# A change to a kernel

A Trainium2 kernel in raw Bass. Each change is traced through the code before it is run; then its result is given, and at the end why.

## The inputs

From the reference program:

~~~python
D_MODEL = 2048
BATCH = 1
SEQ = 256
DEPTH = 1
CHUNK = 64
Q_BLOCK = 128
D_MIX = D_MODEL
HGRN_WIDTH = D_MIX // 2
HGRN_DK = 128
HGRN_HEADS = HGRN_WIDTH // HGRN_DK
HGRN_DV = HGRN_WIDTH // HGRN_HEADS
FOX_WIDTH = D_MIX - HGRN_WIDTH
FOX_HEAD_DIM = 128
FOX_HEADS = FOX_WIDTH // FOX_HEAD_DIM
D_FF = ((8 * D_MODEL // 3 + 255) // 256) * 256
CONV_WIDTH = 3
EPS = 1e-6
FOX_GATE_BIAS_OFFSET = 2.0
IN_SIZES = (HGRN_HEADS * HGRN_DK, HGRN_HEADS * HGRN_DK, HGRN_WIDTH, HGRN_WIDTH,
            FOX_WIDTH, FOX_WIDTH, FOX_WIDTH, FOX_HEADS)
D_IN = sum(IN_SIZES)
DEPTH_2 = 2
N_MEM = 256
N_A_LAYERS = DEPTH_2 // 2
N_B_LAYERS = DEPTH_2 - N_A_LAYERS
HEAD_DIM = 128
MIX_WIDTH = D_MODEL
MEM_HEADS = 4
MEM_WIDTH = MEM_HEADS * HEAD_DIM
BRANCH_WIDTH = MIX_WIDTH - MEM_WIDTH
POOL_WINDOWS = (2, 4, 8, 16)
N_POOL_GROUPS = len(POOL_WINDOWS)
POOL_GROUP = BRANCH_WIDTH // N_POOL_GROUPS
MOBA_HEADS = BRANCH_WIDTH // HEAD_DIM
MOBA_BLOCK = 256
MOBA_TOPK = 3
Q_CHUNK = 64
def setup_inputs(seed=0):
    out = dict(first_inputs(seed))
    for name, value in second_inputs(seed + 1).items():
        if name != "x":
            out[name + "_2"] = value
    return out
def setup_inputs(seed=0):
    import zlib
    import numpy as np
    out = dict(_drawn_inputs(seed))
    spreads = {}
    factors = {'norm1_gain': 2.711,
     'hgrn_norm_gain': 6.517,
     'fox_gate_bias': 3.856,
     'norm2_gain': 4.063,
     'ffn_conv_b': 6.037,
     'final_norm_gain': 2.738,
     'mem_2': 3.74,
     'w_mem_kv_2': 3.602,
     'pool_scale_2': 8.0}
    for name, (base, spread) in spreads.items():
        noise = np.random.default_rng([zlib.crc32(name.encode()), seed]).standard_normal(out[name].shape)
        drawn = base * np.exp(spread * noise) if base else spread * noise
        out[name] = __import__('jax').numpy.asarray(drawn.astype(out[name].dtype))
    for name, factor in factors.items():
        out[name] = (out[name] * factor).astype(out[name].dtype)
    return out
~~~

## The kernel

This version passes the check below. Parts that the changes do not touch are left out, as marked.

~~~python
import concourse.bass as bass
from concourse import mybir
from contextlib import ExitStack
F32 = mybir.dt.float32
F32R = mybir.dt.float32r
BF16 = mybir.dt.bfloat16
U32 = mybir.dt.uint32
ALU = mybir.AluOpType
ACT = mybir.ActivationFunctionType
AX = mybir.AxisListType
P = 128
TOK = 256
TT = TOK // P
D = 2048
KT = D // P
HG = 1024
HH = HG // P
# ... lines 18 to 20 left out
FB = DFF // P
# ... lines 22 to 25 left out
PG = 3
WINDOWS = (2, 4, 8, 16)
PAD = 16
EPS = 1e-6
# ... lines 30 to 33 left out
SLOT = 2048
RAWS = 4
# ... lines 36 to 40 left out
        self.source, self.mats, self.form, self.rhs = source, mats, form, rhs
        self.tile0, self.chunk0 = first
        self.end = (self.tile0 + chunks * tpc, self.chunk0 + chunks)
def program(nc, A):
    ctx = ExitStack()
    with ctx:
        def sb(name, shape, dt=F32):
            return ctx.enter_context(nc.sbuf_tensor(name, shape, dt))
        def sem(name):
            return ctx.enter_context(nc.semaphore(name))
        ident = sb("ident", [P, P])
# ... lines 52 to 54 left out
        rowsel = sb("rowsel", [P, 6])
        headsel = sb("headsel", [P, HH])
        plainsel = sb("plainsel", [P, 2])
# ... lines 58 to 60 left out
        colv = sb("colv", [P, 321])
        convp = sb("convp", [P, FB, 4])
        epsr = sb("epsr", [P, 1])
# ... lines 64 to 66 left out
        lb = sb("lb", [P, HH])
        omlb = sb("omlb", [P, HH])
        lbt = sb("lbt", [P, 4, HH])
# ... lines 70 to 74 left out
        ssq = sb("ssq", [P, TT, 4])
        ssum = sb("ssum", [P, TT])
        nrs = sb("nrs", [P, 4, TT])
        nnm = sb("nnm", [P, TT])
# ... lines 79 to 85 stand in the diff
        K = 1024
        def at(name, kib, shape, dt=F32):
            return nc.alloc_sbuf_tensor_at(name, shape, dt, offset=base + int(kib * K))
        raw = at("raw", 0, [P, RAWS, SLOT])
        hl_ring = at("hl_ring", 32, [P, RINGS, 2, SLOT], F32R)
        hi, lo = hl_ring[:, :, 0, :], hl_ring[:, :, 1, :]
        xt = at("xt", 96, [P, TT, D])
        ahl = at("ahl", 112, [P, KT, 2, TOK], F32R)
# ... lines 94 to 100 stand in the diff
        memh, meml = memhl[:, :, 0, :], memhl[:, :, 1, :]
        normx = at("normx", 80, [P, TT, D])
        rowbuf = at("rowbuf", 176, [P, 2, D])
        ytmp = at("ytmp", 192, [P, 2, 512])
# ... lines 105 to 107 left out
        vrows = at("vrows", 192, [P, 3, P])
# ... lines 109 to 112 left out
        fwhi = at("fwhi", 176, [P, KT, P], F32R)
        fwlo = at("fwlo", 184, [P, KT, P], F32R)
# ... lines 115 to 123 left out
        def blocks(t, n=8):
            return t.rearrange("p (b t) -> p b t", t=TOK)
# ... lines 126 to 130 left out
        G = ctx.enter_context(nc.psum_tensor("G", [P, 4, 512], F32))
        SB = ctx.enter_context(nc.psum_tensor("SB", [P, 2, 512], F32))
        TB = ctx.enter_context(nc.psum_tensor("TB", [P, 512], F32))
        OB = ctx.enter_context(nc.psum_tensor("OB", [P, 512], F32))
        XP = [SB[:, 0, :], SB[:, 1, :], TB[:, :], OB[:, :]]
        memop = nc.dram_tensor("memop_scratch", (P, KT * 2 * TOK), F32R, kind="Internal").ap()
        memkv = nc.dram_tensor("memkv_scratch", (2, P, SLOT), F32, kind="Internal").ap()
        raw_loaded = [sem(f"raw_loaded{s}") for s in range(RAWS)]
        hi_ready, lo_ready, tile_used = sem("hi_ready"), sem("lo_ready"), sem("tile_used")
# ... lines 140 to 153 stand in the diff
        mem_saved, mem_back, row_loaded, res_seq = (sem("mem_saved"), sem("mem_back"), sem("row_loaded"), sem("res_seq"))
        fw_loaded, fb_loaded, fw_hi, fw_lo = sem("fw_loaded"), sem("fb_loaded"), sem("fw_hi"), sem("fw_lo")
        fg_done, fg_seq, fg_act, fw_zero = sem("fg_done"), sem("fg_seq"), sem("fg_act"), sem("fw_zero")
        sel_seq, gate_seq, fg_bias = sem("sel_seq"), sem("gate_seq"), sem("fg_bias")
        f_hi, f_lo, g_silu = sem("f_hi"), sem("f_lo"), sem("g_silu")
# ... lines 159 to 161 left out
        r_sq, r_stat, r_ln, r_rstd, r_seq, r_hi, r_lo = (sem("r_sq"), sem("r_stat"), sem("r_ln"), sem("r_rstd"),
                                                  sem("r_seq"), sem("r_hi"), sem("r_lo"))
        conv_c, conv_1, conv_2, conv_s, h_hi, h_lo = (
            sem("conv_c"), sem("conv_1"), sem("conv_2"), sem("conv_s"), sem("h_hi"), sem("h_lo"))
        s_sc, s_mx, s_exp, s_inv, s_p, s_t, s_tc, s_o, s_tmp = (
            sem("s_scores"), sem("s_max"), sem("s_exp"), sem("s_inv"), sem("s_probs"), sem("s_probsT"),
            sem("s_probsT_sb"), sem("s_out"), sem("s_out_sb"))
# ... lines 169 to 181 left out
        def std(w, col):
            v = kview(w)
            def source(c, t):
                return v[:, t * 8:t * 8 + 8, col + c * 256:col + (c + 1) * 256]
            return source
        def ffn_source(half):
            vg, vu = kview(A["w_ffn_gate"]), kview(A["w_ffn_up"])
            def source(c, t):
                n0 = half * HB * P + (c // 2) * 256
                return (vu if c % 2 else vg)[:, t * 8:t * 8 + 8, n0:n0 + 256]
# ... lines 192 to 194 left out
            def source(c, t):
                k = half * HB + 4 * t
                return v[:, k:k + min(4, HB - 4 * t), c * 512:(c + 1) * 512]
# ... lines 198 to 206 left out
            def source(c, t):
                return v[:, 4 * turn[t]:4 * turn[t] + 4, col + c * 512:col + (c + 1) * 512]
# ... lines 209 to 217 left out
        phases, tiles = {}, []
        at_ = [(0, 0)]
        def add(name, chunks, source, rhs, form="A", tpc=2, size=SLOT, mats=std_mats):
            p = phases[name] = Phase(name, chunks, tpc, size, source, mats, form, rhs, at_[0])
            at_[0] = p.end
            tiles.extend((p, c, t) for c in range(chunks) for t in range(tpc))
        def pairs(hl):
            return lambda k: hl[:, k, :, :]
        def mixed(k):
            return ahl[:, k, :, :] if k < HH else fox_span[:, :, k - HH, :]
        def gathered(k):
            if k >= BB:
# ... lines 230 to 236 stand in the diff
        add("in_fk", 4, std(A["w_in"], 5 * HG), act_ops)
        add("in_fq", 4, std(A["w_in"], 4 * HG), act_ops)
# ... lines 239 to 244 stand in the diff
            add(f"down{half}", 4, down_source(half), h_ops, form="F", tpc=6, size=(SLOT,) * 5 + (SLOT // 2,), mats=down_mats)
        add("mem_k1", 2, std(A["w_mem_kv"][1], 0), act_ops)
        add("in0", 4, std(A["w_in_2"][0], 2 * BR), second_ops)
        add("in0_branch", 6, std(A["w_in_2"][0], 0), second_ops)
# ... lines 249 to 258 left out
        order = list(phases.values())
# ... lines 260 to 271 left out
        def split(eng, act, n):
            if n >= len(tiles):
                return
            size, r, s = tile_size(tiles[n][0], tiles[n][2]), n % RAWS, n % RINGS
            if act:
                eng.wait_ge(raw_loaded[r], (n // RAWS + 1) * 16)
                if n >= RINGS:
                    eng.wait_ge(tile_used, n - RINGS + 1)
                eng.activation(hi[:, s, 0:size], raw[:, r, 0:size], ACT.Copy).then_inc(hi_ready, 1)
            else:
                eng.wait_ge(hi_ready, n + 1)
                eng.tensor_tensor(lo[:, s, 0:size], raw[:, r, 0:size], hi[:, s, 0:size].bitcast(F32),
                                  ALU.subtract).then_inc(lo_ready, 1)
        def cut_phase(eng, act, name, evict, between=None):
            p = phases[name]
            for c in range(p.chunks):
                for t in range(p.tpc):
                    m = c * p.tpc + t
                    split(eng, act, p.tile0 + m + 2)
                    if between is not None:
                        between(m)
# ... lines 293 to 299 stand in the diff
                order = [(mats[b], q) for q in range(len(mats[0][1])) for b in (0, 1)]
# ... lines 301 to 306 stand in the diff
                    eng.matmul(G[:, 2 * pair + b, :], hi[:, s, w], p.rhs(k), start=first and q == 0, stop=False)
                for (b, ks, width, col, first, final), q in order[g:g + 2]:
                    kt, k = ks[q]
                    w = slice(kt * width + col, kt * width + col + P)
# ... lines 311 to 317 stand in the diff
                pair = (p.chunk0 + c) % 2
                for t in range(p.tpc):
# ... lines 320 to 328 left out
                    if t == 0 and p.chunk0 + c >= 2:
                        eng.wait_ge(pair_free[pair], (p.chunk0 + c) // 2)
                    if name.startswith("down") and c == 0:
# ... lines 332 to 338 stand in the diff
                            st, sp = first and q == 0, final and q == len(ks) - 1
                            if p.form == "N":
                                w = slice(kt * width + col, kt * width + col + P)
                                out = G[:, 2 * pair + b // 2, b % 2 * TOK:(b % 2 + 1) * TOK]
                                eng.matmul(out, hi[:, s, w], xhl(k)[:, 0, :], start=st, stop=False)
                                eng.matmul(out, hi[:, s, w], xhl(k)[:, 1, :], start=False, stop=False)
                                last = eng.matmul(out, lo[:, s, w], xhl(k)[:, 0, :], start=False, stop=sp)
# ... lines 346 to 388 left out
        def copy_evict(eng, name, block0, blk=ablk):
# ... lines 390 to 401 left out
        def residual_evict(eng, name, alpha=None, ready=None, stats=False):
            p = phases[name]
            def evict(c):
                chunk_wait(eng, p, c)
                if c == 0 and ready is not None:
                    eng.wait_ge(x_res, ready)
                x = xt[:, :, c * 512:(c + 1) * 512]
                g = 2 * pair_of(p, c)
                if alpha is None:
                    left(eng.tensor_tensor(x, x, G[:, g:g + 2, :], ALU.add), p, c)
                else:
                    left(eng.scalar_tensor_tensor(x, x, alpha, G[:, g:g + 2, :], ALU.mult, ALU.add), p, c)
                if stats:
                    left_wait(eng, p, c)
                    for t in range(TT):
                        eng.bn_stats(lnst[:, t, c, :], x[:, t, :]).then_inc(t_bn, 1)
            return evict
# ... lines 419 to 422 left out
        GAINS = (0, 16, 32, 48)
        HIGHER, LOWER = (ah, ah, o2h, o2h), (al, al, o2l, o2l)
        def squares_evict(eng, name):
            p = phases[name]
            def evict(c):
                left_wait(eng, p, c)
                w = slice(c * 512, (c + 1) * 512)
                for t in range(TT):
                    ins = eng.activation(normx[:, t, w], xt[:, t, w], ACT.Square, accum_out=ssq[:, t, c:c + 1])
# ... lines 432 to 440 stand in the diff
            if u < 3:
# ... lines 442 to 448 stand in the diff
                eng.bn_aggr(lnmv[:, t, :], lnst[:, t, :, :].rearrange("p c s -> p (c s)")).then_inc(t_agg, 1)
            eng.wait_ge(t_agg, first + 2)
        def dve_scale(eng, u):
            if u in (1, 2):
                eng.wait_ge(t_sq, 4 * u)
                eng.tensor_reduce(ssum[:, :], ssq[:, :, :], AX.X, ALU.add).then_inc(t_sum, 1)
# ... lines 455 to 461 stand in the diff
            for t in range(TT):
                if u < 3:
                    ins = eng.tensor_scalar(normx[:, t, :], xt[:, t, :], nrs[:, u, t:t + 1], None, ALU.mult)
                else:
# ... lines 466 to 483 stand in the diff
                    eng.wait_ge(t_y, g + 1)
                    eng.activation(HIGHER[u][:, 2 * g:2 * g + 2, :], blocks(ytmp[:, g % 2, :]), ACT.Copy).then_inc(t_hi, 1)
                    continue
                eng.wait_ge(t_t, 8 * u + g + 1)
                for b in range(2):
                    k = 2 * g + b
                    ins = eng.activation(HIGHER[u][:, k, :], XP[g % 4][:, b * 256:(b + 1) * 256], ACT.Identity,
                                         scale=colv[:, GAINS[u] + k:GAINS[u] + k + 1])
                ins.then_inc(t_hi, 1)
        def dve_turn(eng, u, first):
# ... lines 494 to 533 left out
        FR = 6 * HH
# ... lines 535 to 539 left out
        def pe_heads(eng, H, first=0, end=None):
# ... lines 541 to 580 left out
        def act_heads(eng, H, first=0, end=None):
# ... lines 582 to 601 left out
        def dve_heads(eng, H, first=0, end=None):
# ... lines 603 to 663 left out
        state = [T0[:, 1280 + 384 * b:1664 + 384 * b].rearrange("p (a b) -> p a b", a=3) for b in range(2)]
        QD, KE, GS, OUT = rflat[:, 0, :], rflat[:, 1, :], rflat[:, 3, :], rflat[:, 0, :]
# ... lines 666 to 684 stand in the diff
                q, t = i % 4, i // 4
                sp.dma_start(A["result"][t * P:(t + 1) * P, q * 512:(q + 1) * 512], tok_res(q)[:, t, :]).then_inc(out_stored, 16)
            sp.wait_ge(out_stored, 8 * 16)
        @block.gpsimd
        def _(pool):
            count = [0]
            def link(ins):
# ... lines 692 to 704 stand in the diff
                src = v.rearrange("a (r p) -> (a r) p", p=P)
                pool.dma_start(vrows[r0:r0 + n, tile, :], src).then_inc(vec_loaded, 16)
            link(pool.memset(meanw[:, :], 1.0 / D))
# ... lines 708 to 724 left out
            pool.affine_select(out=rowsel[:, :], in_=rowsel[:, :], compare_op=ALU.is_ge, fill=0.0, base=HH - 1,
                               pattern=[[HH, 6]], channel_multiplier=-1).then_inc(sel_seq, 1)
            for j in range(6):
                pool.dma_start(fbias[j * HH:(j + 1) * HH, :], A["fox_bias"].rearrange("a h -> h a")).then_inc(fb_loaded, 16)
            pool.dma_start(fwraw[:, :, :], A["w_in"][:, 7 * HG:7 * HG + HH].rearrange("(t p) n -> p t n", p=P))\
                .then_inc(fw_loaded, 16)
            pool.wait_ge(vec_t, 1)
            pool.memset(fwhi[:, :, :].bitcast(F32), 0.0).then_inc(fw_zero, 1)
            pool.memset(fwlo[:, :, :].bitcast(F32), 0.0).then_inc(fw_zero, 1)
            def store(l, half):
                pool.dma_start(memkv[l][:, half * 1024:(half + 1) * 1024], stage[:, half * 1024:(half + 1) * 1024])\
# ... lines 736 to 749 stand in the diff
            bring_back(ahl)
            pool.wait_ge(tile_used, phases["down1"].end[0])
            pool.dma_start(rowbuf[:, 0, :], A["final"][0:1, :].broadcast_to([P, D])).then_inc(row_loaded, 16)
            phase_over(pool, "mem_k1")
            store(1, 0)
            pool.wait_ge(stored, 32)
            pool.wait_ge(t_lo, 24)
            pool.dma_start(memA, memkv[0]).then_inc(reloaded, 16)
            pool.wait_ge(tile_used, phases["pool"].end[0])
# ... lines 759 to 766 left out
            pool.wait_ge(stored, 64)
            pool.wait_ge(t_lo, 32)
            pool.dma_start(memB, memkv[1]).then_inc(reloaded, 16)
            pool.wait_ge(s_o, 28)
            for v, row in enumerate(("ln_g", "ln_b")):
                pool.dma_start(lnrow[:, v, :], A[row][1:2, :].broadcast_to([P, D])).then_inc(rows_loaded, 16)
            pool.wait_ge(rows_loaded, 32)
# ... lines 774 to 811 stand in the diff
                pe.matmul(TB[:, :], fwhi[:, k, :], ahl[:, k, :, :], start=k == 0, stop=False)
                last = pe.matmul(TB[:, 0:TOK], fwlo[:, k, :], ah[:, k, :], start=False, stop=k == KT - 1)
            last.then_inc(fg_done, 1)
# ... lines 815 to 876 left out
                    pe_heads(pe, fox, 4 + m, 5 + m)
            pe_phase(pe, "in_fk", between=beside_fk)
# ... lines 879 to 892 stand in the diff
                if m == 0:
                    pe.wait_ge(reloaded, 16)
# ... lines 895 to 897 left out
            pe_phase(pe, "in0_branch", between=beside_branch)
# ... lines 899 to 905 stand in the diff
            pe_phase(pe, "in1")
# ... lines 907 to 922 left out
            pe_phase(pe, "in1_q", between=beside_q)
            pe_phase(pe, "in1_gate", between=beside_gate)
            pe_phase(pe, "out1", halves=(((b_lo, 1),), ((b_lo, 2),), ((b_lo, 3),), ((b_lo, 5),)))
# ... lines 926 to 963 stand in the diff
                    act.activation(rflat[:, 1, :], rflat[:, 1, :], ACT.Sigmoid).then_inc(g_sig, 1)
# ... lines 965 to 967 left out
                if m == 5:
                    act.wait_ge(g_seq, 10)
                    act.activation(T0, B, ACT.Exp).then_inc(g_act, 1)
# ... lines 971 to 1021 left out
            def beside_g(m):
# ... lines 1023 to 1029 left out
                if m == 6:
                    silu_g(2)
                    act.wait_ge(s_tmp, HH)
                    act.activation(fox_hi[:, 4:8, :], ablk[:, 36:40, :], ACT.Copy).then_inc(f_hi, 1)
# ... lines 1034 to 1039 left out
            act.wait_ge(tile_used, phases["in_g"].end[0])
            for b in range(4):
                if b == 2:
# ... lines 1043 to 1050 stand in the diff
                def evict(c):
                    i, n = c // 2, c // 2 + b0
                    if c % 2 == 0:
                        act.wait_ge(gate_sum, n + 1)
                        for b in range(2):
                            f = 2 * n + b
                            act.activation(cbuf[:, b, :], gsum[:, b, :], ACT.Identity, scale=convp[:, f, 2:3],
                                           bias=convp[:, f, 3:4]).then_inc(conv_c, 1)
                    else:
                        act.wait_ge(conv_2, n + 1)
                        act.activation(sbuf_[:, :, :], cbuf[:, :, :], ACT.Silu).then_inc(conv_s, 1)
# ... lines 1062 to 1067 stand in the diff
            act_rstd(act, 2)
            cut_phase(act, True, "mem_k1", no_evict, between=turns(2))
            cut_phase(act, True, "in0", no_evict)
# ... lines 1071 to 1149 left out
        def _(dve):
            counts = {}
            def link(sm, ins):
                key = sm.name
                counts[key] = counts.get(key, 0) + 1
                ins.then_inc(sm, 1)
                dve.wait_ge(sm, counts[key])
            def kv_evict(name):
                p = phases[name]
                def evict(c):
                    chunk_wait(dve, p, c)
                    if name == "mem_k1":
                        dve.wait_ge(stored, 16)
# ... lines 1163 to 1217 stand in the diff
                    dve.wait_ge(g_sig, 1)
                    for h in range(HH):
                        f = head(rflat[:, 1, :], h)
                        ins = dve.tensor_scalar(f, f, omlb[:, h:h + 1], lb[:, h:h + 1], ALU.mult, ALU.add)
                    ins.then_inc(g_seq, 1)
# ... lines 1223 to 1229 stand in the diff
                                               ALU.mult, ALU.add).then_inc(g_seq, 1)
            def beside_i(m):
                if m == 0:
                    dve.wait_ge(fg_done, 1)
                    dve.wait_ge(fb_loaded, 96)
                    dve.tensor_scalar(fx, TB[0:FR, 0:TOK], fbias[0:FR, 0:1], None, ALU.add).then_inc(fg_bias, 1)
                    dve.wait_ge(fg_bias, 1)
                    dve.tensor_tensor(fx, fx, TB[0:FR, TOK:2 * TOK], ALU.add).then_inc(fg_seq, 1)
# ... lines 1238 to 1324 left out
            def beside_g(m):
# ... lines 1326 to 1333 left out
                if m == 7:
                    dve.wait_ge(f_hi, 2)
                    dve.tensor_tensor(fox_lo[:, 4:8, :], ablk[:, 36:40, :], fox_hi[:, 4:8, :].bitcast(F32),
                                      ALU.subtract).then_inc(f_lo, 1)
# ... lines 1338 to 1344 left out
            lower(0)
            gated(3)
# ... lines 1347 to 1354 stand in the diff
                b0 = int(name[-1]) * (HB // 2)
                def evict(c):
                    i, n = c // 2, c // 2 + b0
                    if c % 2 == 0:
# ... lines 1359 to 1366 left out
                        for b in range(2):
                            dve.wait_ge(conv_1, n * 2 + (b + 1))
                            ins = dve.scalar_tensor_tensor(cbuf[:, b, 2:TOK], gsum[:, b, 0:TOK - 2],
                                                           convp[:, 2 * n + b, 0:1],
                                                           cbuf[:, b, 2:TOK], ALU.mult, ALU.add)
                        ins.then_inc(conv_2, 1)
                    else:
# ... lines 1374 to 1378 left out
                        dve.wait_ge(up_mul, n + 1)
                        dve.wait_ge(h_hi, n + 1)
# ... lines 1381 to 1386 stand in the diff
            dve_scale(dve, 2)
            cut_phase(dve, False, "mem_k1", kv_evict("mem_k1"), between=turns(2))
# ... lines 1389 to 1569 left out
~~~

## The check

Each version is built for the chip and then run in the instruction-level simulator with its race detector on. The run must end, and the outputs must be finite and agree with the reference within bounds. A version can fail by a data race, a semaphore race, a deadlock, NaN or inf, wrong values, a read of memory that it has not written, or a refusal by the build. The simulator fills memory that was never written with NaN and refuses most reads of bytes that still belong to an earlier tile.

## Change 1, to the kernel above

~~~diff
--- before.py
+++ after.py
@@ -79,7 +79,6 @@
         lnst = sb("lnst", [P, TT, 4, 6])
         lnmv = sb("lnmv", [P, TT, 2])
         lnrs = sb("lnrs", [P, TT])
-        lnnm = sb("lnnm", [P, TT])
         fwraw = sb("fwraw", [P, KT, HH])
         base = (nc.sbuf_base + 31) // 32 * 32
         ctx.enter_context(nc.sbuf_tensor("fence", [P, 200 * 256], F32))
@@ -94,7 +93,6 @@
         ah, al = ahl[:, :, 0, :], ahl[:, :, 1, :]
         scr = at("scr", 112, [P, 4, SLOT])
         arena = at("arena", 144, [P, 7, SLOT])
-        memtok = at("memtok", 112, [P, TT, D])
         ops2 = at("ops2", 144, [P, KT, 2, TOK], F32R)
         o2h, o2l = ops2[:, :, 0, :], ops2[:, :, 1, :]
         memhl = at("memhl", 144, [P, KT, 2, TOK], F32R)
@@ -140,14 +138,17 @@
         pair_free = [sem("pair_free0"), sem("pair_free1")]
         consts, ident_ready = sem("consts"), sem("ident_ready")
         pool_seq = sem("pool_seq")
-        vec_loaded, x_loaded = sem("vec_loaded"), sem("x_loaded")
-        mem_loaded = [sem(f"mem_loaded{q}") for q in range(4)]
+        vec_loaded = sem("vec_loaded")
+        x_loaded = [sem(f"x_loaded{i}") for i in range(3)]
+        mem_loaded, gain_loaded, gain_t, gain_ready = sem("mem_loaded"), sem("gain_loaded"), sem("gain_t"), sem("gain_ready")
         vec_t, vec_ready = sem("vec_t"), sem("vec_ready")
-        in_t, mem_hi, mem_lo, x_ready = sem("in_t"), sem("mem_hi"), sem("mem_lo"), sem("x_ready")
+        in_t, mem_hi, mem_lo = sem("in_t"), sem("mem_hi"), sem("mem_lo")
+        x_square, x_root, x_rstd, x_sum = sem("x_square"), sem("x_root"), sem("x_rstd"), sem("x_sum")
+        x_scaled, x_rest = sem("x_scaled"), sem("x_rest")
         lb_chain = sem("lb_chain")
         lb_exp = sem("lb_exp")
         stored, reloaded, out_stored = sem("stored"), sem("reloaded"), sem("out_stored")
-        x0_sq, t_sq, t_sum, t_ln, t_rs, t_nm, t_xn = (sem("x0_sq"), sem("t_sq"), sem("t_sum"), sem("t_ln"), sem("t_rs"),
+        t_sq, t_sum, t_ln, t_rs, t_nm, t_xn = (sem("t_sq"), sem("t_sum"), sem("t_ln"), sem("t_rs"),
                                                       sem("t_nm"), sem("t_xn"))
         t_t, t_y, t_hi, t_lo = sem("t_turned"), sem("t_y"), sem("t_hi"), sem("t_lo")
         t_bn, t_agg, x_res = sem("t_bn"), sem("t_agg"), sem("x_res")
@@ -230,7 +231,6 @@
                 return opx[:, k - BB, :, :]
             return opx[:, MH + k, :, :] if k < HH else ops2[:, k, :, :]
         mem_ops, act_ops, h_ops, pool_ops, second_ops = (pairs(memhl), pairs(ahl), pairs(hhl), pairs(phl), pairs(ops2))
-        add("mem_k0", 2, std(A["w_mem_kv"][0], 0), mem_ops)
         add("in_f", 4, std(A["w_in"], HG), act_ops)
         add("in_q", 4, std(A["w_in"], 0), act_ops)
         add("in_i", 2, full_source(A["w_in"], 2 * HG), act_ops, form="F", tpc=4, mats=full_mats)
@@ -239,6 +239,7 @@
         add("in_v", 2, full_source(A["w_in"], 6 * HG), act_ops, form="F", tpc=4, mats=full_mats)
         add("in_g", 4, std(A["w_in"], 3 * HG), act_ops)
         add("out", 4, full_source(A["w_out"], 0, (2, 3, 0, 1)), mixed, form="F", tpc=4, mats=turned_mats)
+        add("mem_k0", 2, std(A["w_mem_kv"][0], 0), mem_ops)
         add("mem_v0", 1, full_source(A["w_mem_kv"][0], 512), mem_ops, form="F", tpc=4, mats=full_mats)
         for half in range(2):
             add(f"ffn{half}", HB, ffn_source(half), act_ops)
@@ -293,7 +294,7 @@
                 evict(c)
         def no_evict(c):
             pass
-        def alternate(eng, p, pair, s, c, t):
+        def alternate(eng, p, pair, s, c, t, hook=None):
             mats = p.mats(c, t)
             last = None
             if len(mats) == 2:
@@ -301,6 +302,8 @@
             else:
                 order = [(mats[0], q) for q in range(len(mats[0][1]))]
             for g in range(0, len(order), 2):
+                if hook is not None:
+                    hook(g // 2)
                 for (b, ks, width, col, first, final), q in order[g:g + 2]:
                     kt, k = ks[q]
                     w = slice(kt * width + col, kt * width + col + P)
@@ -311,7 +314,7 @@
                     last = eng.matmul(G[:, 2 * pair + b, 0:TOK], lo[:, s, w], p.rhs(k)[:, 0, :], start=False,
                                       stop=final and q == len(ks) - 1)
             return last
-        def pe_phase(eng, name, between=None, halves=None):
+        def pe_phase(eng, name, between=None, halves=None, hook=None):
             p = phases[name]
             xhl = p.rhs
             for c in range(p.chunks - (name == "out1")):
@@ -332,7 +335,7 @@
                         eng.wait_ge(h_lo, HB // 2 * int(name[-1]) + min(2 * t + 2, HB // 2))
                     last = None
                     if p.form == "A":
-                        last = alternate(eng, p, pair, s, c, t)
+                        last = alternate(eng, p, pair, s, c, t, hook if m == 0 else None)
                     for b, ks, width, col, first, final in p.mats(c, t) if p.form != "A" else ():
                         bank = 2 * pair + b
                         for q, (kt, k) in enumerate(ks):
@@ -432,9 +435,7 @@
                 ins.then_inc(t_sq, 1)
             return evict
         def act_rstd(eng, u):
-            if u == 0:
-                eng.wait_ge(x0_sq, 2)
-            elif u < 3:
+            if u < 3:
                 eng.wait_ge(t_sum, u)
             else:
                 eng.wait_ge(t_agg, 2)
@@ -442,7 +443,7 @@
                 eng.activation(nrs[:, u, :], ssum[:, :], ACT.Ln, scale=1.0 / D, bias=epsr[:, 0:1]).then_inc(t_ln, 1)
             else:
                 eng.activation(nrs[:, u, :], lnmv[:, :, 1], ACT.Ln, bias=epsl[:, 0:1]).then_inc(t_ln, 1)
-            eng.wait_ge(t_ln, u + 1)
+            eng.wait_ge(t_ln, u)
             eng.activation(nrs[:, u, :], nrs[:, u, :], ACT.Exp, scale=-0.5).then_inc(t_rs, 1)
         def aggregate(eng, first):
             for t in range(TT):
@@ -455,7 +456,7 @@
             if u == 3:
                 eng.wait_ge(t_bn, 8)
                 aggregate(eng, 0)
-            eng.wait_ge(t_rs, u + 1)
+            eng.wait_ge(t_rs, u)
             if u == 3:
                 eng.scalar_tensor_tensor(nnm[:, :], lnmv[:, :, 0], -1.0, nrs[:, 3, :], ALU.mult, ALU.mult).then_inc(t_nm, 1)
                 eng.wait_ge(t_nm, 1)
@@ -466,18 +467,22 @@
                     ins = eng.tensor_scalar(normx[:, t, :], xt[:, t, :], nrs[:, u, t:t + 1], nnm[:, t:t + 1],
                                             ALU.mult, ALU.add)
                 ins.then_inc(t_xn, 1)
+        def pe_turn_group(eng, u, g):
+            if u == 0 and g == 4:
+                eng.wait_ge(x_rest, 1)
+            if u and g == 0:
+                eng.wait_ge(t_xn, 2 * u)
+            if g >= 4:
+                eng.wait_ge(t_y if u == 3 else t_lo, g - 3 if u == 3 else 8 * u + g - 3)
+            for k in range(2):
+                for t in range(TT):
+                    kk = 2 * g + k
+                    last = eng.transpose(XP[g % 4][:, k * 256 + t * P:k * 256 + (t + 1) * P],
+                                         normx[:, t, kk * P:(kk + 1) * P], ident[:, :])
+            last.then_inc(t_t, 1)
         def pe_turn(eng, u, first):
             for g in range(first, first + 4):
-                if g == 0:
-                    eng.wait_ge(t_xn, 2 * (u + 1))
-                if g >= 4:
-                    eng.wait_ge(t_y if u == 3 else t_lo, g - 3 if u == 3 else 8 * u + g - 3)
-                for k in range(2):
-                    for t in range(TT):
-                        kk = 2 * g + k
-                        last = eng.transpose(XP[g % 4][:, k * 256 + t * P:k * 256 + (t + 1) * P],
-                                             normx[:, t, kk * P:(kk + 1) * P], ident[:, :])
-                last.then_inc(t_t, 1)
+                pe_turn_group(eng, u, g)
         def act_turn(eng, u, first):
             for g in range(first, first + 4):
                 if u == 3:
@@ -666,19 +671,11 @@
         block = ctx.enter_context(nc.Block())
         @block.sync
         def _(sp):
-            for q in range(4):
-                for j in range(TT):
-                    sp.dma_start(memtok[:, j, q * 512:(q + 1) * 512],
-                                 A["mem"][j * P:(j + 1) * P, q * 512:(q + 1) * 512]).then_inc(mem_loaded[q], 16)
-            p = phases["mem_k0"]
-            for j in range(1, 4):
-                src = p.source(j // 2, j % 2)
-                dst = raw[:, j, :].rearrange("p (t n) -> p t n", t=src.shape[1])
-                sp.dma_start(dst, src).then_inc(raw_loaded[j], 16)
-                if j == 1:
-                    for t in range(TT):
-                        sp.dma_start(xt[:, t, :], A["x"][t * P:(t + 1) * P, :]).then_inc(x_loaded, 16)
-            for p in order[1:]:
+            sp.dma_start(xt[:, 0, :], A["x"][0:P, :]).then_inc(x_loaded[0], 16)
+            for i in range(2):
+                w = slice(i * 1024, (i + 1) * 1024)
+                sp.dma_start(xt[:, 1, w], A["x"][P:2 * P, w]).then_inc(x_loaded[1 + i], 16)
+            for p in order:
                 sp_phase(sp, p.name)
             for i in range(8):
                 sp.wait_ge(l_out, i + 1)
@@ -692,13 +689,13 @@
                 count[0] += 1
                 ins.then_inc(pool_seq, 1)
                 pool.wait_ge(pool_seq, count[0])
+            link(pool.memset(epsr[:, :], EPS))
             link(pool.memset(ident[:, :], 0.0))
             pool.affine_select(out=ident[:, :], in_=ident[:, :], compare_op=ALU.not_equal, fill=1.0, base=0,
                                pattern=[[-1, P]], channel_multiplier=1).then_inc(ident_ready, 1)
-            link(pool.memset(epsr[:, :], EPS))
             link(pool.memset(epsl[:, :], LN_EPS))
             link(pool.memset(one1[:, :], 1.0))
-            rows = ((A["norm1"], 0, 0, 16), (A["norm2"], 0, 16, 16), (A["final"], 0, 32, 16), (A["ln_g"], 0, 48, 32),
+            rows = ((A["norm2"], 0, 16, 16), (A["final"], 0, 32, 16), (A["ln_g"], 0, 48, 32),
                     (A["ln_b"], 0, 80, 32), (A["pool_scale"], 0, 112, 12), (A["conv_w"][0:2], 1, 0, 88),
                     (A["lbp"], 1, 88, 16), (A["hgain"], 1, 104, 1), (A["conv_w"][2:3], 2, 0, 44), (A["conv_b"], 2, 44, 44))
             for v, tile, r0, n in rows:
@@ -736,14 +733,15 @@
                     .then_inc(stored, 16)
             def bring_back(dst):
                 pool.dma_start(dst[:, :, :, :].rearrange("p k h t -> p (k h t)"), memop).then_inc(mem_back, 16)
+            pool.wait_ge(s_o, HH)
+            for t in range(TT):
+                pool.dma_start(normx[:, t, :], A["mem"][t * P:(t + 1) * P, :]).then_inc(mem_loaded, 16)
             pool.wait_ge(mem_lo, 8)
-            pool.wait_ge(tile_used, 2)
             pool.dma_start(memop, memhl[:, :, :, :].rearrange("p k h t -> p (k h t)")).then_inc(mem_saved, 16)
             phase_over(pool, "mem_k0")
             store(0, 0)
             pool.wait_ge(mem_saved, 16)
-            pool.wait_ge(r_lo, 4)
-            bring_back(memhl)
+            pool.wait_ge(stored, 16)
             left_wait(pool, phases["mem_v0"], 0)
             store(0, 1)
             pool.wait_ge(tile_used, phases["ffn1"].end[0])
@@ -774,38 +772,32 @@
         @block.tensor
         def _(pe):
             pe.wait_ge(ident_ready, 1)
-            for g in range(8):
-                if g % 2 == 0:
-                    pe.wait_ge(mem_loaded[g // 2], 32)
-                if g >= 4:
-                    pe.wait_ge(mem_lo, g - 3)
-                for k in range(2):
-                    for t in range(TT):
-                        kk = 2 * g + k
-                        last = pe.transpose(XP[g % 4][:, k * 256 + t * P:k * 256 + (t + 1) * P],
-                                            memtok[:, t, kk * P:(kk + 1) * P], ident[:, :])
-                last.then_inc(in_t, 1)
+            pe.wait_ge(gain_loaded, 16)
+            pe.transpose(G[:, 3, 0:16], vrows[0:16, 0, :], ident[0:16, 0:16]).then_inc(gain_t, 1)
+            pe.wait_ge(x_scaled, 2)
+            pe_turn(pe, 0, 0)
             def turns(u):
                 def beside(m):
                     if m in (1, 2):
-                        if u == 0 and m == 1:
-                            pe.wait_ge(vec_ready, 1)
                         pe_turn(pe, u, 4 * (m - 1))
                 return beside
             def normed(u):
                 return (((t_lo, 8 * u + 4),), ((t_lo, 8 * u + 8),))
-            first_turns = turns(0)
-            def beside_first(m):
+            def first_tile(k):
+                if k and k % 2 == 0:
+                    pe_turn_group(pe, 0, 3 + k // 2)
+                if k % 2 == 0:
+                    pe.wait_ge(t_lo, k // 2 + 1)
+            def beside_f(m):
                 if m == 0:
+                    pe_turn_group(pe, 0, 7)
+                if m == 1:
                     pe.wait_ge(consts, 1)
-                    pe.wait_ge(mem_lo, 8)
-                    pe.wait_ge(vec_loaded, 11 * 16)
+                    pe.wait_ge(vec_loaded, 10 * 16)
                     for v, n in enumerate((124, 105, 88)):
                         last = pe.transpose(XP[0][:, v * P:v * P + n], vrows[0:n, v, :], ident[0:n, 0:n])
                     last.then_inc(vec_t, 1)
-                first_turns(m)
-            pe_phase(pe, "mem_k0", between=beside_first, halves=(((mem_lo, 4),), ((mem_lo, 8),)))
-            pe_phase(pe, "in_f", halves=normed(0))
+            pe_phase(pe, "in_f", between=beside_f, halves=((), ((t_lo, 8),)), hook=first_tile)
             pe_phase(pe, "in_q")
             pe.wait_ge(fw_lo, 1)
             for k in range(KT):
@@ -879,14 +871,30 @@
             pe_phase(pe, "in_fq", between=beside_fq)
             pe_phase(pe, "in_v", between=beside_v)
             pe_phase(pe, "in_g", between=beside_g)
-            pe_phase(pe, "out", halves=(((f_lo, 1),), ((f_lo, 2),), ((r_lo, 2),), ((r_lo, 4),)))
-            pe.wait_ge(mem_back, 16)
+            def beside_out(m):
+                if m not in (2, 3):
+                    return
+                if m == 2:
+                    pe.wait_ge(s_tmp, HH)
+                    pe.wait_ge(mem_loaded, 32)
+                for g in range(4 * (m - 2), 4 * (m - 2) + 4):
+                    if g >= 4:
+                        pe.wait_ge(mem_lo, g - 3)
+                    for k in range(2):
+                        for t in range(TT):
+                            kk = 2 * g + k
+                            last = pe.transpose(XP[g % 4][:, k * 256 + t * P:k * 256 + (t + 1) * P],
+                                                normx[:, t, kk * P:(kk + 1) * P], ident[:, :])
+                    last.then_inc(in_t, 1)
+            pe_phase(pe, "out", between=beside_out, halves=(((f_lo, 1),), ((f_lo, 2),), ((r_lo, 2),), ((r_lo, 4),)))
+            pe.wait_ge(mem_lo, 8)
+            pe_phase(pe, "mem_k0")
             pe_phase(pe, "mem_v0", between=turns(1))
             pe_phase(pe, "ffn0", halves=normed(1))
             pe_phase(pe, "down0")
             pe_phase(pe, "ffn1")
             pe_phase(pe, "down1")
-            pe.wait_ge(mem_back, 32)
+            pe.wait_ge(mem_back, 16)
             pe_phase(pe, "mem_k1", between=turns(2))
             pe_phase(pe, "in0", halves=normed(2))
             def beside_branch(m):
@@ -899,7 +907,7 @@
             pe_phase(pe, "in0_gate")
             pe_phase(pe, "pool")
             pe_phase(pe, "out0", halves=(((pm_l, 2),), ((pm_l, 3),), ((pm_l, 4),), ((a_lo, 1),)))
-            pe.wait_ge(mem_back, 48)
+            pe.wait_ge(mem_back, 32)
             pe_phase(pe, "mem_v1", between=turns(3))
             pe_phase(pe, "kvs_k", halves=normed(3))
             pe_phase(pe, "kvs_v")
@@ -926,38 +934,41 @@
             pe_last_chunk(pe, "out1")
         @block.scalar
         def _(act):
-            p = phases["mem_k0"]
-            act.dma_start(raw[:, 0, :].rearrange("p (t n) -> p t n", t=8), p.source(0, 0)).then_inc(raw_loaded[0], 16)
-            for g in range(8):
-                act.wait_ge(in_t, g + 1)
-                act.activation(memh[:, 2 * g:2 * g + 2, :], blocks(XP[g % 4]), ACT.Copy).then_inc(mem_hi, 1)
-                if g == 3:
-                    split(act, True, 0)
+            act.dma_start(vrows[0:16, 0, :], A["norm1"].rearrange("a (r p) -> (a r) p", p=P)).then_inc(gain_loaded, 16)
+            act.wait_ge(ident_ready, 1)
+            act.activation(lnrs[:, 0:1], epsr[:, 0:1], ACT.Sqrt)
+            act.wait_ge(x_loaded[0], 16)
+            act.activation(normx[:, 0, :], xt[:, 0, :], ACT.Square, accum_out=ssum[:, 0:1]).then_inc(x_square, 1)
+            act.wait_ge(x_square, 1)
+            act.activation(nrs[:, 0, 0:1], ssum[:, 0:1], ACT.Sqrt, scale=1.0 / D, bias=epsr[:, 0:1]).then_inc(x_root, 1)
+            for i in range(2):
+                w = slice(i * 1024, (i + 1) * 1024)
+                act.wait_ge(x_loaded[1 + i], 16)
+                act.activation(normx[:, 1, w], xt[:, 1, w], ACT.Square, accum_out=ssq[:, 1, i:i + 1]).then_inc(x_square, 1)
+            act.wait_ge(x_sum, 1)
+            act.activation(nrs[:, 0, 1:2], ssum[:, 1:2], ACT.Sqrt, scale=1.0 / D, bias=epsr[:, 0:1]).then_inc(x_root, 1)
+            act.wait_ge(x_rstd, 2)
+            act.activation(normx[:, 1, 1024:2048], xt[:, 1, 1024:2048], ACT.Copy, scale=nrs[:, 0, 1:2]).then_inc(x_rest, 1)
+            split(act, True, 0)
+            act.wait_ge(gain_ready, 1)
+            act_turn(act, 0, 0)
+            act_turn(act, 0, 4)
             split(act, True, 1)
-            act.wait_ge(consts, 1)
-            act.wait_ge(x_loaded, 32)
-            for t in range(TT):
-                act.activation(normx[:, t, :], xt[:, t, :], ACT.Square, accum_out=ssum[:, t:t + 1]).then_inc(x0_sq, 1)
-            act_rstd(act, 0)
             def turns(u):
                 def beside(m):
                     if m in (1, 2):
                         act_turn(act, u, 4 * (m - 1))
                 return beside
-            first_turns = turns(0)
-            def beside_first(m):
-                if m == 1:
-                    act.wait_ge(vec_ready, 1)
-                first_turns(m)
-            cut_phase(act, True, "mem_k0", no_evict, between=beside_first)
-            act.wait_ge(lb_chain, 3)
-            act.activation(lbt[:, 2:4, :], lbt[:, 0:2, :], ACT.Exp).then_inc(lb_exp, 1)
-            act.wait_ge(fw_loaded, 16)
-            act.wait_ge(fw_zero, 2)
-            for j in range(6):
-                ins = act.activation(fwhi[:, :, j * HH:(j + 1) * HH], fwraw[:, :, :], ACT.Copy)
-            ins.then_inc(fw_hi, 1)
-            cut_phase(act, True, "in_f", no_evict)
+            def beside_f(m):
+                if m == 3:
+                    act.wait_ge(lb_chain, 3)
+                    act.activation(lbt[:, 2:4, :], lbt[:, 0:2, :], ACT.Exp).then_inc(lb_exp, 1)
+                    act.wait_ge(fw_loaded, 16)
+                    act.wait_ge(fw_zero, 2)
+                    for j in range(6):
+                        ins = act.activation(fwhi[:, :, j * HH:(j + 1) * HH], fwraw[:, :, :], ACT.Copy)
+                    ins.then_inc(fw_hi, 1)
+            cut_phase(act, True, "in_f", no_evict, between=beside_f)
             def beside_q(m):
                 if m == 0:
                     phase_over(act, "in_f")
@@ -1043,8 +1054,16 @@
                     silu_g(3)
                 act.wait_ge(r_seq, 5 + b)
                 act.activation(ah[:, 2 * b:2 * b + 2, :], ablk[:, 2 * b:2 * b + 2, :], ACT.Copy).then_inc(r_hi, 1)
-            cut_phase(act, True, "out", squares_evict(act, "out"))
+            def beside_out(m):
+                if m in (2, 3):
+                    for g in range(4 * (m - 2), 4 * (m - 2) + 4):
+                        act.wait_ge(in_t, g + 1)
+                        if g == 0:
+                            act.wait_ge(r_lo, 4)
+                        act.activation(memh[:, 2 * g:2 * g + 2, :], blocks(XP[g % 4]), ACT.Copy).then_inc(mem_hi, 1)
+            cut_phase(act, True, "out", squares_evict(act, "out"), between=beside_out)
             act_rstd(act, 1)
+            cut_phase(act, True, "mem_k0", no_evict)
             cut_phase(act, True, "mem_v0", full_evict(act, "mem_v0", mem_values), between=turns(1))
             def ffn_evict(name):
                 b0 = int(name[-1]) * (HB // 2)
@@ -1062,6 +1081,7 @@
                         act.wait_ge(up_mul, n + 1)
                         act.activation(hh[:, 2 * i:2 * i + 2, :], hv[:, :, :], ACT.Copy).then_inc(h_hi, 1)
                 return evict
+            act.wait_ge(mem_saved, 16)
             for half in range(2):
                 cut_phase(act, True, f"ffn{half}", ffn_evict(f"ffn{half}"))
                 cut_phase(act, True, f"down{half}", squares_evict(act, "down1") if half else no_evict)
@@ -1163,55 +1183,59 @@
                     dst = blocks(stage[:, c * 512:(c + 1) * 512])
                     left(fold(dve, dst, pair_of(p, c)), p, c)
                 return evict
-            for g in range(8):
-                dve.wait_ge(mem_hi, g + 1)
-                dve.tensor_tensor(meml[:, 2 * g:2 * g + 2, :], blocks(XP[g % 4]),
-                                  memh[:, 2 * g:2 * g + 2, :].bitcast(F32), ALU.subtract).then_inc(mem_lo, 1)
-                if g == 3:
-                    split(dve, False, 0)
+            dve.wait_ge(gain_t, 1)
+            dve.tensor_copy(colv[:, 0:16], G[:, 3, 0:16]).then_inc(gain_ready, 1)
+            dve.wait_ge(x_root, 1)
+            dve.reciprocal(nrs[:, 0, 0:1], nrs[:, 0, 0:1]).then_inc(x_rstd, 1)
+            dve.wait_ge(x_rstd, 1)
+            dve.tensor_scalar(normx[:, 0, :], xt[:, 0, :], nrs[:, 0, 0:1], None, ALU.mult).then_inc(x_scaled, 1)
+            dve.wait_ge(x_square, 3)
+            dve.tensor_tensor(ssum[:, 1:2], ssq[:, 1, 0:1], ssq[:, 1, 1:2], ALU.add).then_inc(x_sum, 1)
+            dve.wait_ge(x_root, 2)
+            dve.reciprocal(nrs[:, 0, 1:2], nrs[:, 0, 1:2]).then_inc(x_rstd, 1)
+            dve.wait_ge(x_rstd, 2)
+            dve.tensor_scalar(normx[:, 1, 0:1024], xt[:, 1, 0:1024], nrs[:, 0, 1:2], None, ALU.mult).then_inc(x_scaled, 1)
+            split(dve, False, 0)
+            dve.wait_ge(gain_ready, 1)
+            dve_turn(dve, 0, 0)
+            dve_turn(dve, 0, 4)
             split(dve, False, 1)
-            dve.wait_ge(consts, 1)
-            dve_scale(dve, 0)
             def turns(u):
                 def beside(m):
                     if m in (1, 2):
                         dve_turn(dve, u, 4 * (m - 1))
                 return beside
-            first_turns = turns(0)
-            def beside_first(m):
-                if m == 0:
+            def beside_f(m):
+                if m == 1:
+                    dve.wait_ge(consts, 1)
                     dve.wait_ge(vec_t, 1)
-                    dve.tensor_copy(colv[:, 0:124], XP[0][:, 0:124])
+                    dve.tensor_copy(colv[:, 16:124], XP[0][:, 16:124])
                     dve.tensor_copy(colv[:, 124:229], XP[0][:, P:P + 105])
                     dve.tensor_copy(colv[:, 229:317], XP[0][:, 2 * P:2 * P + 88]).then_inc(vec_ready, 1)
                     dve.wait_ge(vec_ready, 1)
-                first_turns(m)
-            cut_phase(dve, False, "mem_k0", kv_evict("mem_k0"), between=beside_first)
-            dve.tensor_copy(convp[:, :, 0:2], colv[:, 124:212].rearrange("p (j b) -> p b j", j=2))
-            dve.tensor_copy(convp[:, :, 2:4], colv[:, 229:317].rearrange("p (j b) -> p b j", j=2))
-            p0, p1 = colv[:, 212:220], colv[:, 220:228]
-            link(lb_chain, dve.tensor_tensor(lbt[:, 2, :], p0, p1, ALU.max))
-            dve.tensor_tensor(lbt[:, 0, :], p0, lbt[:, 2, :], ALU.subtract).then_inc(lb_chain, 1)
-            dve.tensor_tensor(lbt[:, 1, :], p1, lbt[:, 2, :], ALU.subtract).then_inc(lb_chain, 1)
-            counts[lb_chain.name] = 3
-            dve.wait_ge(lb_exp, 1)
-            link(lb_chain, dve.tensor_tensor(lbt[:, 0, :], lbt[:, 2, :], lbt[:, 3, :], ALU.add))
-            link(lb_chain, dve.reciprocal(lbt[:, 1, :], lbt[:, 0, :]))
-            link(lb_chain, dve.tensor_tensor(lb[:, :], lbt[:, 2, :], lbt[:, 1, :], ALU.mult))
-            link(lb_chain, dve.tensor_scalar(omlb[:, :], lb[:, :], -1.0, 1.0, ALU.mult, ALU.add))
-            dve.wait_ge(fw_hi, 1)
-            for j in range(6):
-                w = slice(j * HH, (j + 1) * HH)
-                ins = dve.tensor_tensor(fwlo[:, :, w], fwraw[:, :, :], fwhi[:, :, w].bitcast(F32), ALU.subtract)
-            ins.then_inc(fw_lo, 1)
-            dve.wait_ge(sel_seq, 2)
-            link(gate_seq, dve.tensor_reduce(plainsel[0:FR, :], rowsel[0:FR, :].rearrange("p (a b) -> p a b", a=2), AX.X, ALU.add))
-            link(gate_seq, dve.tensor_scalar(rowsel[0:FR, 3:6], rowsel[0:FR, 3:6], -1.0, None, ALU.mult))
-            dve.tensor_reduce(headsel[0:FR, :], ident[0:FR, 0:FR].rearrange("p (j h) -> p h j", j=6), AX.X, ALU.add)\
-                .then_inc(sel_seq, 1)
-            def beside_f(m):
-                if m == 1:
-                    dve.wait_ge(mem_saved, 16)
+                    dve.tensor_copy(convp[:, :, 0:2], colv[:, 124:212].rearrange("p (j b) -> p b j", j=2))
+                    dve.tensor_copy(convp[:, :, 2:4], colv[:, 229:317].rearrange("p (j b) -> p b j", j=2))
+                    p0, p1 = colv[:, 212:220], colv[:, 220:228]
+                    link(lb_chain, dve.tensor_tensor(lbt[:, 2, :], p0, p1, ALU.max))
+                    dve.tensor_tensor(lbt[:, 0, :], p0, lbt[:, 2, :], ALU.subtract).then_inc(lb_chain, 1)
+                    dve.tensor_tensor(lbt[:, 1, :], p1, lbt[:, 2, :], ALU.subtract).then_inc(lb_chain, 1)
+                    counts[lb_chain.name] = 3
+                if m == 3:
+                    dve.wait_ge(lb_exp, 1)
+                    link(lb_chain, dve.tensor_tensor(lbt[:, 0, :], lbt[:, 2, :], lbt[:, 3, :], ALU.add))
+                    link(lb_chain, dve.reciprocal(lbt[:, 1, :], lbt[:, 0, :]))
+                    link(lb_chain, dve.tensor_tensor(lb[:, :], lbt[:, 2, :], lbt[:, 1, :], ALU.mult))
+                    link(lb_chain, dve.tensor_scalar(omlb[:, :], lb[:, :], -1.0, 1.0, ALU.mult, ALU.add))
+                    dve.wait_ge(fw_hi, 1)
+                    for j in range(6):
+                        w = slice(j * HH, (j + 1) * HH)
+                        ins = dve.tensor_tensor(fwlo[:, :, w], fwraw[:, :, :], fwhi[:, :, w].bitcast(F32), ALU.subtract)
+                    ins.then_inc(fw_lo, 1)
+                    dve.wait_ge(sel_seq, 2)
+                    link(gate_seq, dve.tensor_reduce(plainsel[0:FR, :], rowsel[0:FR, :].rearrange("p (a b) -> p a b", a=2), AX.X, ALU.add))
+                    link(gate_seq, dve.tensor_scalar(rowsel[0:FR, 3:6], rowsel[0:FR, 3:6], -1.0, None, ALU.mult))
+                    dve.tensor_reduce(headsel[0:FR, :], ident[0:FR, 0:FR].rearrange("p (j h) -> p h j", j=6), AX.X, ALU.add)\
+                        .then_inc(sel_seq, 1)
             cut_phase(dve, False, "in_f", copy_evict(dve, "in_f", 8), between=beside_f)
             def beside_q(m):
                 if m == 0:
@@ -1223,7 +1247,6 @@
                 if m == 3:
                     dve.wait_ge(g_act, 1)
                     dve.tensor_scalar(rflat[:, 1, :], rflat[:, 1, :], -1.0, 1.0, ALU.mult, ALU.add).then_inc(g_seq, 1)
-                    dve.wait_ge(stored, 16)
                 if m in (3, 4):
                     for h in range(4 * (m - 3), 4 * (m - 3) + 4):
                         dve.tensor_tensor_scan(head(B, h), scanmask[:, :], head(T0, h), 0.0,
@@ -1347,8 +1370,15 @@
             lower(1)
             lower(2)
             lower(3)
-            cut_phase(dve, False, "out", residual_evict(dve, "out"))
+            def beside_out(m):
+                if m in (2, 3):
+                    for g in range(4 * (m - 2), 4 * (m - 2) + 4):
+                        dve.wait_ge(mem_hi, g + 1)
+                        dve.tensor_tensor(meml[:, 2 * g:2 * g + 2, :], blocks(XP[g % 4]),
+                                          memh[:, 2 * g:2 * g + 2, :].bitcast(F32), ALU.subtract).then_inc(mem_lo, 1)
+            cut_phase(dve, False, "out", residual_evict(dve, "out"), between=beside_out)
             dve_scale(dve, 1)
+            cut_phase(dve, False, "mem_k0", kv_evict("mem_k0"))
             cut_phase(dve, False, "mem_v0", no_evict, between=turns(1))
             def ffn_evict(name):
                 p = phases[name]
@@ -1381,6 +1411,8 @@
                         dve.tensor_tensor(hl[:, 2 * i:2 * i + 2, :], hv[:, :, :], hh[:, 2 * i:2 * i + 2, :].bitcast(F32),
                                           ALU.subtract).then_inc(h_lo, 1)
                 return evict
+            dve.wait_ge(mem_saved, 16)
+            dve.wait_ge(stored, 16)
             for half in range(2):
                 cut_phase(dve, False, f"ffn{half}", ffn_evict(f"ffn{half}"))
                 cut_phase(dve, False, f"down{half}", residual_evict(dve, f"down{half}"))
~~~

### Trace

1. The hunks in order.
 - `lnnm` and `memtok` go. `x_loaded` becomes three semaphores, `mem_loaded` becomes one, and `gain_*` and `x_*` are new.
 - `mem_k0` moves from first phase to just after `out`.
 - `alternate` gets a `hook`. The `t_ln`, `t_rs` and `t_xn` thresholds drop by one use.
 - `pe_turn_group` is split out. SP loads `xt` and then runs `sp_phase` for every phase.
 - Pool makes `epsr` first, drops `norm1` from `rows`, and loads mem into `normx` after `s_o`. One `bring_back` goes.
 - PE transposes the gain into G bank 3, turns x in the first tile of `in_f`, and turns mem in `out` at m=2,3.
 - ACT and DVE do the first norm with Sqrt plus reciprocal. Constant work moves into `beside_f`, and `mem_saved`/`stored` waits move before ffn.

2. First norm, row tile 0. ACT waits `x_loaded[0]` ≥16, squares into `normx[:, 0, :]` with the sum in `ssum[:, 0:1]`, and increments `x_square` to 1. It then waits 1 and writes `nrs[:, 0, 0:1]`, raising `x_root` to 1. DVE waits `x_root` 1, takes the reciprocal, waits `x_rstd` 1 and overwrites `normx[:, 0, :]`. The write after ACT's square is ordered through `x_square` and `x_root`.

3. Row tile 1. Two squares bring `x_square` to 3. DVE waits 3, adds `ssq[:, 1, 0:1]` and `ssq[:, 1, 1:2]`, and raises `x_sum`. ACT waits `x_sum`, takes the root (`x_root` 2), and DVE makes `x_rstd` 2. DVE writes columns 0:1024 and ACT writes 1024:2048, which are disjoint. ACT's copy over its own square in that half follows `x_sum`, which needed `x_square` 3. `ACT.Copy` with a `[P,1]` scale is new beside the `Identity` use; the Trainium skill page "ScalarE: Activation LUTs" allows per-partition pointer scales, so the operand looks legal. sqrt(mean+eps) followed by reciprocal equals the old formula.

4. Early Sqrt reads `epsr`. Pool links the `epsr` memset before the ident memset, and `ident_ready` comes after both, so the value is written. Its output `lnrs[:, 0:1]` is scratch here.

5. Gain. The ACT queue loads `vrows[0:16, 0, :]` and PE waits `gain_loaded` 16. The transpose takes 16 x 128 with a 16 x 16 identity and writes 128 x 16 into G bank 3. DVE copies to `colv[:, 0:16]` and ACT waits `gain_ready`. Does `in_f` chunk 1 overwrite bank 3 before that copy? No `pair_free` wait applies below chunk 2, but PE has already waited `t_lo` ≥1, and DVE produces it after `wait_ge(gain_ready, 1)`. The bank is free by then.

6. Turn u=0. Groups 0 to 3 read columns 0:1023 of both rows after `x_scaled` 2. Group 4 waits `x_rest` and `t_lo` ≥1. A std tile has 2 matrices of 8 k, so `order` has 16 entries and `g // 2` equals q, 0 to 7. Hook 0 waits `t_lo` 1 (k 0,1). Hook 2 runs group 4 and waits 2 (k 2,3). Hook 4 runs group 5 and waits 3; hook 6 runs group 6 and waits 4 (k 6,7). Group 7 sits in `beside_f(0)`, and tile 1 waits `t_lo` 8. Is `between` called after the tile? The PE call line is left out; the old code's halves, `mem_lo` 4 for tile 0 with `mem_lo` 8 awaited in `beside_first(0)`, make sense only that way.

7. Could tile 0 deadlock? ACT and DVE split tile 0 before their turns, so PE has its weights. Their second turn needs `t_t` 5 to 8, which PE gives at hooks 2, 4, 6 and then group 7. Tile 1 is split afterwards, before PE needs it. No cycle appears.

8. `beside_f`. PE at m=1 waits `vec_loaded` 160, and `rows` now has ten entries, so the count matches. XP[0] was last read by group 4, covered by `t_lo` 8. DVE at m=1 waits `vec_t` and raises `lb_chain` to 3. ACT at m=3 waits it, then `fw_zero`, which Pool makes after `vec_t`. DVE at m=3 waits `lb_exp` and `fw_hi`. ACT has already done split 5, needing `tile_used` 3, which PE reaches through tiles 0 to 2. It progresses.

9. SP: tiles 0 to 3 now go through `sp_phase`, whose body is left out, so its guard for n below RAWS cannot be read.

10. Thresholds. `t_ln` and `t_rs` rise once per u=1,2,3, so `u` is right. `t_xn` rises twice per u, so `2 * u` is right.

11. Mem into `normx`. Pool waits `s_o` 8, then DMAs into 80..96 KiB. PE's x transposes precede its `s_o` increments. Whether a fox or HGRN scratch shares that span sits in omitted lines. PE waits `mem_loaded` 32 before group 0. ACT's squares in `out` also write `normx`, in evict(0) after m=3. `beside_out(3)` has waited `in_t` 8 there, so all transposes are finished.

12. XP in `out`. PE at m=2 has waited `s_tmp` 8 and `r_lo` 2. `s_tmp` 8 places the fox heads' reads of XP behind. Groups 4 to 7 wait `mem_lo` 1 to 4. Before `mem_k0` PE waits `mem_lo` 8, which also frees XP for turn u=1.

13. `memhl` covers 144..176 KiB, arena slots 0 to 3. ACT waits `r_lo` 4 before its first write, so the HGRN result is consumed. `out` keeps reading `fox_span` in chunks 1 to 3; its address is not printed. It is written during `in_g`, so it cannot be `ahl`. The fox output is at `ablk` 32:40, above `memhl`, which fits a span above too.

14. Removed waits. `mem_saved` and `stored` 16 protected arena writes in `in_f` and `in_q`; mem is not there yet. Both reappear before ffn on DVE. ACT waits only `mem_saved`, but its first ffn write follows `gate_sum`, and `hh` follows `up_mul`, both from DVE. `stored` 32 is issued only after Pool has seen 16.

15. `mem_back` now counts 16 and then 32, matching one fewer `bring_back`. Pool waits `mem_saved` before any readback. The `mem_k0` splits stay contiguous: ACT and DVE run `out`, `mem_k0`, `mem_v0` in phase order. Two chunks moved, so pair parity is unchanged for `in_f`.

16. Weighing. No printed line shows a fault. The riskiest new access is the mem load and squares sharing `normx`, closed by `act.wait_ge(in_t, g + 1)` reaching 8. What remains is hidden placement of fox scratch against 80..96 KiB and of `fox_span`. The forecast is a pass, with a data race as the main alternative.

Verdict before the run: it passes the check (chance of passing: 73 in 100).

### Result

The version passed the check. It also gave the right result on a Trainium2 chip.

## Why change 1 passed

A near version failed with a semaphore race:

~~~text
SemaphoreRace: PE (I-924) waits for semaphore $129 x_half >= 2, which can be met by DVE (I-13974) (incremented it to 1), DVE (I-13980) (incremented it to 2) and also by DVE (I-13974) (incremented it to 1), Activation (I-12228) (incremented it to 3): on hardware the wait may pass after either.
~~~

From that version to this one (the hunks that bear on the fault; one other is left out):

~~~diff
--- before.py
+++ after.py
@@ -144,5 +144,6 @@
         vec_t, vec_ready = sem("vec_t"), sem("vec_ready")
         in_t, mem_hi, mem_lo = sem("in_t"), sem("mem_hi"), sem("mem_lo")
-        x_square, x_root, x_rstd, x_sum, x_half = sem("x_square"), sem("x_root"), sem("x_rstd"), sem("x_sum"), sem("x_half")
+        x_square, x_root, x_rstd, x_sum = sem("x_square"), sem("x_root"), sem("x_rstd"), sem("x_sum")
+        x_scaled, x_rest = sem("x_scaled"), sem("x_rest")
         lb_chain = sem("lb_chain")
         lb_exp = sem("lb_exp")
@@ -469,5 +470,5 @@
         def pe_turn_group(eng, u, g):
             if u == 0 and g == 4:
-                eng.wait_ge(x_half, 3)
+                eng.wait_ge(x_rest, 1)
             if u and g == 0:
                 eng.wait_ge(t_xn, 2 * u)
@@ -773,5 +775,5 @@
             pe.wait_ge(gain_loaded, 16)
             pe.transpose(G[:, 3, 0:16], vrows[0:16, 0, :], ident[0:16, 0:16]).then_inc(gain_t, 1)
-            pe.wait_ge(x_half, 2)
+            pe.wait_ge(x_scaled, 2)
             pe_turn(pe, 0, 0)
             def turns(u):
@@ -947,5 +949,5 @@
             act.activation(nrs[:, 0, 1:2], ssum[:, 1:2], ACT.Sqrt, scale=1.0 / D, bias=epsr[:, 0:1]).then_inc(x_root, 1)
             act.wait_ge(x_rstd, 2)
-            act.activation(normx[:, 1, 1024:2048], xt[:, 1, 1024:2048], ACT.Copy, scale=nrs[:, 0, 1:2]).then_inc(x_half, 1)
+            act.activation(normx[:, 1, 1024:2048], xt[:, 1, 1024:2048], ACT.Copy, scale=nrs[:, 0, 1:2]).then_inc(x_rest, 1)
             split(act, True, 0)
             act.wait_ge(gain_ready, 1)
@@ -1187,5 +1189,5 @@
             dve.reciprocal(nrs[:, 0, 0:1], nrs[:, 0, 0:1]).then_inc(x_rstd, 1)
             dve.wait_ge(x_rstd, 1)
-            dve.tensor_scalar(normx[:, 0, :], xt[:, 0, :], nrs[:, 0, 0:1], None, ALU.mult).then_inc(x_half, 1)
+            dve.tensor_scalar(normx[:, 0, :], xt[:, 0, :], nrs[:, 0, 0:1], None, ALU.mult).then_inc(x_scaled, 1)
             dve.wait_ge(x_square, 3)
             dve.tensor_tensor(ssum[:, 1:2], ssq[:, 1, 0:1], ssq[:, 1, 1:2], ALU.add).then_inc(x_sum, 1)
@@ -1193,5 +1195,5 @@
             dve.reciprocal(nrs[:, 0, 1:2], nrs[:, 0, 1:2]).then_inc(x_rstd, 1)
             dve.wait_ge(x_rstd, 2)
-            dve.tensor_scalar(normx[:, 1, 0:1024], xt[:, 1, 0:1024], nrs[:, 0, 1:2], None, ALU.mult).then_inc(x_half, 1)
+            dve.tensor_scalar(normx[:, 1, 0:1024], xt[:, 1, 0:1024], nrs[:, 0, 1:2], None, ALU.mult).then_inc(x_scaled, 1)
             split(dve, False, 0)
             dve.wait_ge(gain_ready, 1)
~~~

The easiest place to break is the hand-over of x to the first turns. After `x_rstd` reaches 2, DVE scales `normx[:, 1, 0:1024]` and ACT scales `normx[:, 1, 1024:2048]`; nothing orders these two. PE's groups 0 to 3 read columns 0 to 1023 of both rows, so they need exactly the two DVE writes. The line that keeps this right is `pe.wait_ge(x_scaled, 2)`: only the two DVE `tensor_scalar` instructions increment `x_scaled`. ACT's half has its own `x_rest`, awaited at `if u == 0 and g == 4`.

In the near version all three instructions incremented `x_half`. The message says that `x_half >= 2` can be met by DVE I-13974 and I-13980, or by I-13974 and Activation I-12228. In the second case PE could transpose row tile 1 before DVE has scaled its first half (stale data on a chip: likely, not run). The rule comes from the message: a wait must not be reachable through different sets of increments.

Change 1 also adds `pool.wait_ge(stored, 16)`, so `store(0, 1)` cannot supply increments while `store(0, 0)` is in flight. The printed hunks of the near diff do not show whether the near version had this line. The DMA page warns of such a case, since two DMAs in flight on one semaphore can blur its count. The message does not name that pair.

The trace in hindsight. The forecast was right. Step 6 matched `x_scaled` 2 to groups 0 to 3 and `x_rest` to group 4, and step 3 noted that the halves are disjoint. Neither asked which engines increment each semaphore, which is what separates this version from the near one; the last step ranked the `normx` load as riskiest instead. Step 14 did close the second shared count: `stored` 32 comes only after Pool has seen 16. Recounted: ten entries in `rows` give 160, hooks 0, 2, 4, 6 wait `t_lo` 1 to 4, and `mem_back` reaches 16 and 32. Steps 6, 9, 11, 12, 13 and 14 rested partly on left-out lines; the checker pass settles the doubts on scratch placement and SP's first tiles for the checker, and the chip run gave a right result.

To carry over. When one buffer's production is split over two engines that run unordered, list every increment of the semaphore that the consumer waits on. A threshold below the total is sound only if one fixed set of increments can reach it.
